# A change to a kernel

A Trainium2 kernel in Tile for eight cores. Each change is traced through the code before it is run; then its result is given, and at the end why.

## The inputs

From the reference program:

~~~python
D_MODEL = 1024
BATCH = 1
SEQ = 512
DEPTH = 2
N_META = 16
CHUNK = 64
PAD = CHUNK - N_META
N_MIXERS = 2
RMS_EPS = 1e-6
RET_HEADS = 4
RET_DK = 256
RET_DV = 512
RET_QK = RET_HEADS * RET_DK
RET_V = RET_HEADS * RET_DV
RET_IN = 2 * RET_QK + 2 * RET_V
ROPE_BASE = 10000.0
DN_HEADS = 8
DN_DK = 128
DN_DV = 256
DN_QK = DN_HEADS * DN_DK
DN_V = DN_HEADS * DN_DV
DN_CONV_CH = 2 * DN_QK + DN_V
DN_IN = DN_CONV_CH + DN_V + 2 * DN_HEADS
CONV_K = 4
FFN_HIDDEN = ((8 * D_MODEL + 3 * 256 - 1) // (3 * 256)) * 256
N_RET_LAYERS = (DEPTH + 1) // 2
N_DN_LAYERS = DEPTH // 2
kernel_name = "hybrid_retention_gated_deltanet_meta"
_drawn_inputs = setup_float32
def setup_float32(seed: int = 0) -> dict:
    key = jax.random.key(0)
    ks = jax.random.split(key, 20)
    f32 = jnp.float32
    nrm = lambda k, shape, fan_in: jax.random.normal(k, shape, f32) * (fan_in ** -0.5)
    gain = lambda k, shape: 1.0 + 0.02 * jax.random.normal(k, shape, f32)
    dt = jnp.exp(jax.random.uniform(ks[9], (N_DN_LAYERS, DN_HEADS), f32)
                 * (math.log(0.1) - math.log(0.001)) + math.log(0.001))
    return {
        "x": jax.random.normal(ks[0], (BATCH, SEQ, D_MODEL), f32),
        "meta_tokens": jax.random.normal(ks[1], (N_META, D_MODEL), f32),
        "mix_norm_w": gain(ks[2], (DEPTH, D_MODEL)),
        "ffn_norm_w": gain(ks[3], (DEPTH, D_MODEL)),
        "ret_w_in": nrm(ks[4], (N_RET_LAYERS, D_MODEL, RET_IN), D_MODEL),
        "ret_gn_w": gain(ks[5], (N_RET_LAYERS, RET_DV)),
        "ret_w_out": nrm(ks[6], (N_RET_LAYERS, RET_V, D_MODEL), RET_V),
        "dn_w_in": nrm(ks[7], (N_DN_LAYERS, D_MODEL, DN_IN), D_MODEL),
        "dn_conv_w": nrm(ks[8], (N_DN_LAYERS, CONV_K, DN_CONV_CH), CONV_K),
        "dn_a_log": jnp.log(jax.random.uniform(ks[10], (N_DN_LAYERS, DN_HEADS), f32, 1.0, 16.0)),
        "dn_dt_bias": dt + jnp.log(-jnp.expm1(-dt)),
        "dn_norm_w": gain(ks[11], (N_DN_LAYERS, DN_DV)),
        "dn_w_out": nrm(ks[12], (N_DN_LAYERS, DN_V, D_MODEL), DN_V),
        "ffn_w_gate": nrm(ks[13], (DEPTH, D_MODEL, FFN_HIDDEN), D_MODEL),
        "ffn_w_up": nrm(ks[14], (DEPTH, D_MODEL, FFN_HIDDEN), D_MODEL),
        "ffn_w_down": nrm(ks[15], (DEPTH, FFN_HIDDEN, D_MODEL), FFN_HIDDEN),
        "final_norm_w": gain(ks[16], (D_MODEL,)),
    }
def setup_float32(seed=0):
    import zlib
    import numpy as np
    out = dict(_drawn_inputs(seed))
    spreads = {}
    factors = {'ffn_norm_w': 3.005, 'ret_gn_w': 3.975, 'dn_norm_w': 6.46, 'final_norm_w': 2.86}
    for name, (base, spread) in spreads.items():
        noise = np.random.default_rng([zlib.crc32(name.encode()), seed]).standard_normal(out[name].shape)
        drawn = base * np.exp(spread * noise) if base else spread * noise
        out[name] = __import__('jax').numpy.asarray(drawn.astype(out[name].dtype))
    for name, factor in factors.items():
        out[name] = (out[name] * factor).astype(out[name].dtype)
    return out
def setup_inputs():
    return {k: jnp.asarray(v).astype(jnp.bfloat16) for k, v in setup_float32(0).items()}
~~~

## The kernel

This version passes the check below. Parts that the changes do not touch are left out, as marked.

~~~python
import ml_dtypes
import numpy as np
import concourse.bass as bass
import concourse.tile as tile
from concourse import mybir
F32 = mybir.dt.float32
BF16 = mybir.dt.bfloat16
F16 = mybir.dt.float16
ALU = mybir.AluOpType
ACT = mybir.ActivationFunctionType
AX = mybir.AxisListType
P = 128
D = 1024
NTOK = 528
C = 88
G = 3
T = 2 * C
NCH = 6
EPS = 1e-6
GROUPS = [list(range(8))]
ORDER = "404343144043040001220313030133201011102113103321032102211032212213202020231100120003031221121110002023233233210201313001002221002100211011112012022012202010201201330201010203312102311201210210120212102312132124120120220211200103302210201121112222200011110222124444444444444444440102244444204441"
def input_shard_spec():
    w8 = ("core_a", "core_b", "hbm")
    return {
        "ret_w_out": (None, None, w8),
        "dn_w_out": (None, None, w8),
        "ffn_w_down": (None, None, w8),
        "ffn_norm_w": (None, w8),
        "final_norm_w": (w8,),
        "dn_a_log": (None, w8),
        "dn_dt_bias": (None, w8),
    }
def _tables():
    f32 = np.float32
    half = 128
    inv_freq = (10000.0 ** (-np.arange(half, dtype=f32) / half)).astype(f32)
    pos = np.arange(NTOK, dtype=f32)
    ang = (inv_freq[:, None] * pos[None, :]).astype(f32)
    rope = np.concatenate([np.cos(ang), np.sin(ang)], axis=1).astype(np.float16)
    lg = np.log1p(-np.exp2(-5.0 - np.arange(4, dtype=np.float64)))
    x = np.arange(C + NTOK)[None, :] - C
    p = np.arange(C)[:, None]
    rel = x - p
    dec = np.stack(
        [np.where(rel >= 0, np.exp(lg[h] * np.maximum(rel, 0)), 0.0) / 16.0 for h in range(4)]
    ).astype(f32)
    i = np.arange(C)
    eye = np.eye(C)
    strict_u = (i[None, :] > i[:, None]).astype(f32)
    f32blob = np.zeros((P, 2 * C), f32)
    f32blob[:C, 0:C] = eye
    f32blob[:C, C:2 * C] = strict_u
    blk = lambda b: (i[:, None] // b == i[None, :] // b).astype(f32)
    b16, b32, b64, b128 = blk(16), blk(32), blk(64), np.ones((C, C))
    f16blob = np.concatenate([eye, -b16, -(b32 - b16), -(b64 - b32), -(b128 - b64)], axis=1).astype(np.float16)
    bfblob = np.concatenate([np.eye(P), np.ones((P, P))], axis=1).astype(ml_dtypes.bfloat16)
    selpair = np.zeros((8, 8), f32)
    for r in range(8):
        selpair[r, r] = 1.0
        selpair[r, r ^ 1] = 1.0
    return rope, dec, f32blob, f16blob, bfblob, selpair
def kernel(tc, ins, outs):
    nc = tc.nc
    rope_np, dec_np, f32_np, f16_np, bf_np, sel_np = _tables()
    consts = (
        nc.inline_tensor(rope_np, name="c_rope"),
        nc.inline_tensor(dec_np, name="c_dec"),
        nc.inline_tensor(f32_np, name="c_f32"),
        nc.inline_tensor(f16_np, name="c_f16"),
        nc.inline_tensor(bf_np, name="c_bf"),
        nc.inline_tensor(sel_np, name="c_sel"),
    )
    from contextlib import ExitStack
    with ExitStack() as es:
        E = mybir.EngineType
        es.enter_context(tc.manual_schedule(engines={E.PE, E.DVE, E.Activation, E.Pool}))
        _Build(tc, ins, outs, consts, es).run()
class _Clock:
    LAT = 180.0
    def __init__(self):
        self.free = {"PE": 0.0, "DVE": 0.0, "ACT": 0.0, "POOL": 0.0, "DMA": 0.0}
        self.wrote = {}
        self.last = 0.0
    @staticmethod
    def key(ap):
        return ap.tensor.name
    def send(self, src, dst, nbytes):
        go = max(self.free["POOL"], self.wrote[src][1] + self.LAT) + 50
        self.free["POOL"] = go
        self.free["DMA"] = max(self.free["DMA"], go + 370) + (nbytes * 2.85 if nbytes > 64 else 16)
        arrived = self.free["DMA"] + 350
        self.wrote[dst] = ("DMA", arrived)
        return arrived
    def load(self, after, dst, ns):
        pass
    def store(self, src, ns):
        pass
    def op(self, eng, cost, reads, writes):
        t = self.free[eng]
        for k in reads:
            e, w = self.wrote.get(k, (eng, 0.0))
            t = max(t, w if e == eng else w + self.LAT)
        end = t + cost
        self.free[eng] = end
        for k in writes:
            self.wrote[k] = (eng, end)
        self.last = max(self.last, end)
        return end
def _free(ap):
    n = 1
    for d in ap.shape[1:]:
        n *= d
    return n
class _Engine:
    def __init__(self, clk, name, eng):
        self._clk, self._name, self._eng = clk, name, eng
    def __getattr__(self, op):
        fn = getattr(self._eng, op)
        clk, name = self._clk, self._name
        def call(*args, **kw):
            aps = [a for a in list(args) + list(kw.values()) if hasattr(a, "tensor")]
            out = kw.get("out", args[0] if args else None)
            reads = [clk.key(a) for a in aps if a is not out]
            writes = [clk.key(out)] + ([clk.key(kw["accum_out"])] if "accum_out" in kw else [])
            n = _free(out) if op != "tensor_reduce" else max(_free(a) for a in aps)
            if name == "DVE":
                half = op == "tensor_tensor" and all(a.dtype in (BF16, F16) for a in aps)
                rate = {"tensor_copy": 0.26 if out.dtype == F16 else 1.05, "tensor_tensor_scan": 1.93}.get(op, 1.05)
                if op == "tensor_scalar" and out.dtype == BF16:
                    rate = 0.26
                cost = 62 + n * (0.52 if half else rate) + (60 if op == "scalar_tensor_tensor" else 0)
            elif name == "ACT":
                cost = 100 + 0.7 * n + (80 if hasattr(kw.get("scale", 1), "tensor") else 0)
            else:
                cost = 660 if kw.get("op") == ALU.pow else 90 + 2.3 * n
            clk.op(name, cost, reads, writes)
            ins_ = fn(*args, **kw)
# ... lines 138 to 141 left out
class _Build:
    def __init__(self, tc, ins, outs, consts, es):
        self.tc, self.nc, self.ins, self.out = tc, tc.nc, ins, outs[0]
        self.clk = _Clock()
        self.V = _Engine(self.clk, "DVE", tc.nc.vector)
        self.A = _Engine(self.clk, "ACT", tc.nc.scalar)
        self.Q = _Engine(self.clk, "POOL", tc.nc.gpsimd)
        self.consts, self.es = consts, es
        nc = tc.nc
        pool = lambda name, bufs, **kw: es.enter_context(tc.tile_pool(name=name, bufs=bufs, **kw))
        self.cp = pool("const", 1)
        self.wp = pool("weights", 1)
        self.rp = pool("recv", 1)
# ... lines 155 to 157 left out
        self.sm = pool("small", 4)
        self.psp = pool("psp", 6, space=bass.MemoryType.PSUM)
        self.pop = pool("pop", 1, space=bass.MemoryType.PSUM)
    def u(self, pool, shape, dt, name):
        return pool.tile(shape, dt, name=name, tag=name)
    def L(self, g, shape, dt, name, slot=None):
        return self.lane.tile(shape, dt, name=f"{name}{g}", tag=f"{slot or name}_{g}")
    def X(self, shape, dt, name, tag=None):
        return self.tmp.tile(shape, dt, name=name, tag=tag or name)
    def S(self, shape, name, dt=F32):
        return self.sm.tile(shape, dt, name=name, tag=name)
    def PS(self, shape, name, dt=F32):
        return self.psp.tile(shape, dt, name=name, tag="ps")
    def mm(self, out, lhsT, rhs, start, stop):
        per = 4 if rhs.dtype == F32 else 1
        self.clk.op(
            "PE", max(_free(out), 40) * per / 2.1 + 4, [_Clock.key(lhsT), _Clock.key(rhs)], [_Clock.key(out)]
        )
        self.nc.tensor.matmul(out, lhsT, rhs, start=start, stop=stop)
    def tp(self, out, src, ident):
        self.clk.op("PE", _free(out) / 2.1 + 4, [_Clock.key(src)], [_Clock.key(out)])
        self.nc.tensor.transpose(out, src, ident)
    def load(self):
        nc, ins, u = self.nc, self.ins, self.u
        cp, wp = self.cp, self.wp
        rope_d, dec_d, f32_d, f16_d, bf_d, sel_d = self.consts
        ld = nc.sync.dma_start
        def late(ns, **kw):
            last, key = self.clk.last_dve
            self.hold(ld(**kw), last)
            self.clk.load(key, _Clock.key(kw["out"]), ns)
        la = nc.scalar.dma_start
        xall = wp.tile([C, NCH, D], BF16, name="xall", tag="late")
        x2d = ins["x"][0]
        pid = nc.sync.partition_id()
        head = nc.sync.snap(pid // 2)
        hpar = nc.sync.snap(pid % 2)
        hid = nc.sync.snap(pid * 19 // 7 * 128)
        la(out=xall[0:16, 0, :], in_=ins["meta_tokens"][:, :])
        la(out=xall[16:C, 0, :], in_=x2d[0:72, :])
        bfc = u(cp, [P, 2 * P], BF16, "bfc")
        nc.gpsimd.dma_start(out=bfc[:], in_=bf_d[:, :])
        la(out=xall[:, 1:2, :], in_=x2d[72:160, :].rearrange("(c p) d -> p c d", p=C))
        self.ident, self.ones = bfc[:, 0:P], bfc[:, P:2 * P]
        self.xall = xall
        rows0 = u(cp, [8, P], BF16, "rows0")
        nc.gpsimd.dma_start(out=rows0[:], in_=ins["mix_norm_w"][0].rearrange("(k p) -> k p", p=P))
        self.rows0 = rows0
        wr = ins["ret_w_in"][0].rearrange("(k p) c -> p k c", p=P)
        win = {i: wp.tile([P, 8, 256], BF16, name=f"win{i}", tag=f"win{i}") for i in (0, 2, 3)}
        self.win = win
        ld(out=win[0][:], in_=wr[:, :, bass.ds(head * 256 + hpar * 1024, 256)])
        ld(out=win[2][:], in_=wr[:, :, bass.ds(pid * 256 + 2048, 256)])
        ld(out=xall[:, 2:4, :], in_=x2d[160:336, :].rearrange("(c p) d -> p c d", p=C))
        ropet = u(cp, [P, 2, NTOK], F16, "ropet")
        ld(out=ropet[:], in_=rope_d[:, :].rearrange("p (a t) -> p a t", a=2))
        ld(out=win[3][:], in_=wr[:, :, bass.ds(pid * 256 + 4096, 256)])
        ld(out=xall[:, 4:6, :], in_=x2d[336:512, :].rearrange("(c p) d -> p c d", p=C))
        self.ropet = ropet
        self.id16 = u(cp, [P, P], F16, "id16")
        self.slot = nc.vector.snap(nc.vector.partition_id() // 2 * 2)
        def load_misc():
            dect = u(cp, [C, C + NTOK], F32, "dect")
            late(657, out=dect[:], in_=dec_d[bass.ds(head, 1)].rearrange("a p x -> (a p) x"))
            self.dect = dect
            sel = u(cp, [P, 8], F32, "sel")
            late(56, out=sel[:], in_=sel_d[bass.ds(pid, 1), :].rearrange("a x -> (a x)").partition_broadcast(P))
            self.sel = sel
        def load_rows():
            rows = u(cp, [24, P], BF16, "rows")
            late(
                112, out=rows[4:6, :],
                in_=ins["ret_gn_w"][0, bass.ds(hpar * 256, 256)].rearrange("(p a) -> a p", a=2),
            )
            late(1, out=rows[0:1, :], in_=ins["mix_norm_w"][1:2, bass.ds(pid * P, P)])
            late(3, out=rows[1:3, :], in_=ins["ffn_norm_w"][:, :])
            late(1, out=rows[3:4, :], in_=ins["final_norm_w"][:].rearrange("(a p) -> a p", a=1))
            late(112, out=rows[6:8, :], in_=ins["dn_norm_w"][0].rearrange("(p a) -> a p", a=2))
            cw = ins["dn_conv_w"][0]
            for m, off in enumerate([pid * P, pid * P + 1024, pid * 256 + 2048, pid * 256 + 2048 + P]):
                late(6, out=rows[8 + 4 * m:12 + 4 * m, :], in_=cw[:, bass.ds(off, P)])
            self.rows = rows
            alog = u(cp, [P, 2], BF16, "alog")
            late(20, out=alog[:, 0:1], in_=ins["dn_a_log"][0].partition_broadcast(P))
            late(20, out=alog[:, 1:2], in_=ins["dn_dt_bias"][0].partition_broadcast(P))
            self.alog = alog
        def load_consts():
            f32c = u(cp, [P, 2 * C], F32, "f32c")
            late(273, out=f32c[:], in_=f32_d[:, :])
            f16c = u(cp, [C, 5, C], F16, "f16c")
            late(235, out=f16c[:], in_=f16_d[:, :].rearrange("p (a t) -> p a t", a=5))
            self.f16c = f16c
            self.ident32, self.strict_u = f32c[0:C, 0:C], f32c[0:C, C:2 * C]
        def load_xmine():
            xmine = u(cp, [C, NCH, P], BF16, "xmine")
            late(25, out=xmine[0:16, 0, :], in_=ins["meta_tokens"][:, bass.ds(pid * P, P)])
            late(110, out=xmine[16:C, 0, :], in_=x2d[0:72, bass.ds(pid * P, P)])
            late(
                700, out=xmine[:, 1:6, :], in_=x2d[72:512, bass.ds(pid * P, P)].rearrange("(c p) d -> p c d", p=C)
            )
            self.xmine = xmine
        self.wout, self.wgu, self.wdn = [], [], []
        def load_out(l, key, hf):
            if hf == 0:
                self.wout.append(u(wp, [P, 16, P], BF16, f"wout{l}"))
            late(
                800,
                out=self.wout[l][:, 8 * hf:8 * hf + 8, :].rearrange("p (r a) c -> p r (a c)", a=2),
                in_=ins[key][0, 1024 * hf:1024 * hf + 1024].rearrange("(r p a) c -> p r (a c)", p=P, a=2),
            )
        def load_gu(l, i):
            if i == 0:
                self.wgu.append(wp.tile([P, 8, 2, 384], BF16, name=f"wgu{l}", tag="wgu0" if l == 0 else "late"))
            src = ins["ffn_w_up" if i // 2 else "ffn_w_gate"][l].rearrange("(k p) c -> p k c", p=P)
            k = slice(4 * (i % 2), 4 * (i % 2) + 4)
            late(1190, out=self.wgu[l][:, k, i // 2, :], in_=src[:, k, bass.ds(hid, 384)])
        def load_dn(l, i):
            if i == 0:
                self.wdn.append(u(wp, [P, 8, 3, P], BF16, f"wdn{l}"))
            d = self.wdn[l]
            src = ins["ffn_w_down"][l]
            def rows(r0, n, q0, q1):
                first = 19 * r0 // 7 * P
                v = src[first:first + 384 * n]
                return v.rearrange("(r q) c -> q r c", q=384)[q0:q1]
            def pair(ns, r0, n):
                late(
                    ns,
                    out=d[:, r0:r0 + n, 0:2, :].rearrange("p r a c -> p r (a c)"),
                    in_=rows(r0, n, 0, 256).rearrange("(p a) r c -> p r a c", a=2),
                )
# ... lines 289 to 297 left out
        def load_ba():
            wba = u(wp, [P, 8, 2], BF16, "wba")
            late(450, out=wba[:, :, 0:1], in_=wd[:, :, bass.ds(pid + 6144, 1)])
            late(450, out=wba[:, :, 1:2], in_=wd[:, :, bass.ds(pid + 6152, 1)])
            self.wba = wba
        def load_dn_in(i, hf):
            if hf == 0:
                self.wdq.append(wp.tile([P, 8, 2, P], BF16, name=f"wdq{i}", tag=f"win{i}"))
# ... lines 306 to 316 left out
        def parts(key, need, n, step):
            return [(key if i == n - 1 else None, need if i == 0 else None, lambda i=i: step(i)) for i in range(n)]
# ... lines 319 to 338 left out
    def setup(self):
        nc, u, cp, rp, st = self.nc, self.u, self.cp, self.rp, self.st
        self.zb = u(cp, [P, P], BF16, "zb")
        self.V.memset(self.zb[:], 0.0)
        nh = u(cp, [P, 8], F32, "neghalf")
        self.V.memset(nh[:], -0.5)
        ph = u(cp, [P, 8], F32, "poshalf")
        self.V.memset(ph[:], 0.5)
        self.neghalf, self.poshalf = nh, ph
        self.ones32 = u(cp, [C, P], F32, "ones32")
        self.V.memset(self.ones32[:], 1.0)
        self.zeros = u(cp, [P, C], F32, "zeros")
        self.V.memset(self.zeros[:], 0.0)
        self.hres = [u(st, [P, T], F32, f"h{g}") for g in range(G)]
        self.hs = [u(st, [P, T + 2], BF16, f"hs{g}") for g in range(G)]
# ... lines 354 to 356 left out
        self.pot = [self.pop.tile([P, 512], F32, name=f"pot{i}", tag=f"pot{i}") for i in range(2)]
# ... lines 358 to 367 left out
        self.cur = sbf
        self.colw = u(cp, [P, 24], F32, "colw")
        self.colw0 = u(cp, [P, 8], F32, "colw0")
        self.cdiag = u(cp, [P, 16, P], BF16, "cdiag")
        self.rv_s = [u(rp, [C, 8, 2], F32, f"rvs{g}") for g in range(G)]
        self.rv_t = [u(rp, [P, 8, 2 * P + 2], BF16, f"rvh_{g}") for g in range(G)]
        self.rv_h = [t[:, :, 0:T + 2] for t in self.rv_t]
        self.rv_f = [u(rp, [P, 8, 3, T], BF16, f"rvf_{g}") for g in range(G)]
        self.rv_o = [t[:, :, 0:2, :] for t in self.rv_f]
        shared = [t[:] for t in self.rv_s + self.rv_t + self.rv_f]
        self.cc = self.es.enter_context(
            self.tc.collective(replica_groups=GROUPS, shared_outs=shared, sems=10 * G)
        )
        self.sem_i = 0
        self.done = {}
    def columns(self):
        nc, u, cp = self.nc, self.u, self.cp
        colw = self.colw
        ps = self.PS([P, 24], "ps_rows", BF16)
        nc.tensor.transpose(ps[:], self.rows[:], self.ident[0:24, 0:24])
        self.V.tensor_copy(colw[:], ps[:])
        self.gnh = u(cp, [P, 2], F32, "gnh")
        self.V.tensor_scalar(self.gnh[:], colw[:, 4:6], 0.5, None, op0=ALU.mult)
        self.dnh = u(cp, [P, 2], F32, "dnh")
        self.V.tensor_scalar(self.dnh[:], colw[:, 6:8], 0.5, None, op0=ALU.mult)
        nega = u(cp, [P, 1], F32, "nega")
        self.A.activation(nega[:], self.alog[:, 0:1], ACT.Exp)
        self.V.tensor_scalar(nega[:], nega[:], -1.0, None, op0=ALU.mult)
        self.nega = nega
        self.dtb = u(cp, [P, 1], F32, "dtb")
        self.V.tensor_copy(self.dtb[:], self.alog[:, 1:2])
    def conv_diag(self, half):
        for j in range(8 * half, 8 * half + 8):
            self.V.tensor_scalar(
                self.cdiag[:, j, :], self.ident, self.colw[:, 8 + j:9 + j], None, op0=ALU.mult
            )
    def gather(self, dst, src):
        s = self.cc.sems[self.sem_i]
        self.sem_i += 1
        pat = {2: "R p a -> S p R a", 3: "R p a b -> S p R a b"}[len(src.shape)]
        inc = self.cc.remote_dma_broadcast_einops(dst, src, remote_sem=s, repeat=pat)
        self.cc.wait_inc(s, inc, acquire=[dst])
        self.arrive = self.clk.send(_Clock.key(src), _Clock.key(dst), _free(src) * (2 if src.dtype == BF16 else 4))
    def flag(self, key):
        self.done[key] = 1
    def hold(self, dma, other):
        self.tc.add_manual_dep(
            dma.ins, other.ins.name,
            mybir.DependencyInfo(mybir.DependencyClass.Sync, mybir.DependencyReason.DATA),
            reason="keeps the DMA queues short while the exchanges run",
        )
    def b2(self, ap, n=C):
        return ap.unsqueeze(1).to_broadcast([C, 2, n])
    def rsqrt(self, dst, src, n, mul, eps, nm):
        t = self.S([C, n], nm + "_t")
        self.V.tensor_scalar(t[:], src, mul, eps, op0=ALU.mult, op1=ALU.add)
        self.Q.tensor_tensor(dst, t[:], self.neghalf[0:C, 0:n], op=ALU.pow)
    def diag(self, g, col):
        dg = self.L(g, [C, 2, C], BF16, "dg")
        self.V.tensor_tensor(
            dg[:], self.b2(self.ident[0:C, 0:C]), col.unsqueeze(2).to_broadcast([C, 2, C]), op=ALU.mult
        )
        return dg
    def bcast_rows(self, dg, nm):
        pb = self.PS([P, T], nm + "_pb")
        for c in range(2):
            self.mm(pb[:, c * C:(c + 1) * C], self.ones[0:C, :], dg[:, c, :], True, True)
        return pb
    def proj(self, w, xn, nm):
        ps = self.PS([P, 2, T], "pj_" + nm)
        for m in range(2):
            for k in range(8):
                self.mm(ps[:, m, :], w(k, m), xn[:, k, :], k == 0, k == 7)
            if m == 0:
                yield "go"
        return ps
    def silu2(self, ps, out):
        t = self.X([P, 2, T], BF16, "th")
        tt = t[0:ps.shape[0], 0:ps.shape[1], :] if len(ps.shape) == 3 else t[0:ps.shape[0], 0, :]
        self.A.activation(tt, ps, ACT.Tanh, scale=0.5)
        self.V.scalar_tensor_tensor(out, tt, 1.0, ps, op0=ALU.add, op1=ALU.mult)
    def squares(self, g, src):
        n = src.shape[1]
        sq = self.L(g, [P, 2, T], BF16, "sq")
        self.A.activation(sq[:, 0:n, :], src, ACT.Square)
        return sq[:, 0:n, :]
    def sq_cols(self, sq, nm):
        n = sq.shape[1]
        pc = self.PS([C, 2], "pc_" + nm)
        for c in range(2):
            for m in range(n):
                self.mm(pc[:, c:c + 1], sq[:, m, c * C:(c + 1) * C], self.ones[:, 0:1], m == 0, m == n - 1)
        return pc
    def gate_mul(self, g, po, sg, gw):
        og = self.L(g, [P, 2, T], F32, "og")
        for m in range(2):
            self.V.scalar_tensor_tensor(
                og[:, m, :], po[:, m, :], gw[:, m:m + 1], sg[:, m, :], op0=ALU.mult, op1=ALU.mult
            )
        return og
    def gate_send(self, g, og, dg):
        pb = self.bcast_rows(dg, "or")
        snd = self.L(g, [P, 2, T], BF16, "osend")
        self.V.tensor_tensor(
            snd[:], og[:], pb[:].unsqueeze(1).to_broadcast([P, 2, T]), op=ALU.mult
        )
        self.gather(self.rv_o[g], snd[:])
    def out_psum(self, i):
        self.last_pot = i % 2
        return self.pot[i % 2][:, 0:2 * T].rearrange("p (m t) -> p m t", m=2)
    def pulses(self):
        while True:
            for _ in range(4):
                self.nc.tensor.matmul(self.pot[1 - self.last_pot][:, 384:512], self.zb[:], self.zb[:], start=True, stop=True)
            yield
    def wait_for(self, key):
        while key not in self.done:
            yield "poll"
    def x_scale(self, g):
        ss = self.S([C, 2], "ss0")
        for c in range(2):
            junk = self.cdiag[0:C, 8 * c:8 * c + 8, :].rearrange("p a b -> p (a b)")
            self.A.activation(junk, self.xall[:, 2 * g + c, :], ACT.Square, accum_out=ss[:, c:c + 1])
        s = self.L(g, [C, 2], F32, "s0")
        self.rsqrt(s[:], ss[:], 2, 1.0 / D, EPS, "n0")
        return s, self.L(g, [C, 2, C], BF16, "xdg")
    def x_diag(self, s, dg):
        self.V.tensor_tensor(
            dg[:], self.b2(self.ident[0:C, 0:C]), s[:].unsqueeze(2).to_broadcast([C, 2, C]), op=ALU.mult
        )
    def x_cols(self, g, right):
        xn = self.L(g, [P, 8, T], BF16, "xn")
        for hf in range(2):
            for c in range(2):
                pt = self.PS([P, 4, C], "pt")
                for k in range(4):
                    kk = 4 * hf + k
                    self.mm(pt[:, k, :], self.xall[:, 2 * g + c, kk * P:(kk + 1) * P], right(c), True, True)
                if (g, hf, c) == (0, 0, 0):
                    ps = self.PS([P, 8], "ps_rows0", BF16)
                    self.tp(ps[:], self.rows0[:], self.ident[0:8, 0:8])
                    self.V.tensor_copy(self.colw0[:], ps[:])
                self.V.tensor_tensor(
                    xn[:, 4 * hf:4 * hf + 4, c * C:(c + 1) * C], pt[:],
                    self.colw0[:, 4 * hf:4 * hf + 4].unsqueeze(2).to_broadcast([P, 4, C]), op=ALU.mult,
                )
        if g == G - 1:
            self.flag("xall")
        return xn
    def rope(self, x, dst, g):
        cs = self.ropet[:, 0, g * T:(g + 1) * T].unsqueeze(1).to_broadcast([P, 2, T])
        sn = self.ropet[:, 1, g * T:(g + 1) * T].unsqueeze(1).to_broadcast([P, 2, T])
        a = self.X([P, 2, T], F16, "ra", "fat")
        b = self.X([P, 2, T], F16, "rb", "fas")
        self.V.tensor_tensor(a[:], x[:], cs, op=ALU.mult)
        self.V.tensor_tensor(b[:], x[:], sn, op=ALU.mult)
        self.V.tensor_tensor(dst[:, 0, :], a[:, 0, :], b[:, 1, :], op=ALU.subtract)
        self.V.tensor_tensor(dst[:, 1, :], a[:, 1, :], b[:, 0, :], op=ALU.add)
    def stage_a0(self, g):
        nc, win, qkr, vall = self.nc, self.win, self.qkr, self.vall
        raw = g == 0
        yield ("at", [3300, 7900, 11300][g])
        if raw:
            xn = self.x_cols(g, lambda c: self.ident[0:C, 0:C])
            s, dg = self.x_scale(g)
        else:
            s, dg = self.x_scale(g)
            self.x_diag(s, dg)
            yield
            xn = self.x_cols(g, lambda c: dg[:, c, :])
        yield ("at", 5300)
        pq = (yield from self.proj(lambda k, m: win[0][:, k, m * P:(m + 1) * P], xn, "q"))
        if raw:
            self.x_diag(s, dg)
            pb = self.bcast_rows(dg, "xb")
            sb = self.L(g, [P, T], F32, "sb", "eg")
            self.A.copy(sb[:], pb[:])
            row = sb[:].unsqueeze(1).to_broadcast([P, 2, T])
        rx = self.X([P, 2, T], F16, "rx", "n2")
        if raw:
            self.V.tensor_tensor(rx[:], pq[:], row, op=ALU.mult)
        else:
            self.A.copy(rx[:], pq[:])
        snd = self.L(g, [P, 2, T], BF16, "osend")
# ... lines 552 to 592 left out
        for p in range(g + 1):
            ps_ = self.PS([C, 2, T], "sc")
            lo = [C if p == g else 0, 0]
            for s_ in range(2):
                jc = 2 * p + 1 - s_
# ... lines 598 to 604 left out
            if p == g:
                for s_ in range(2):
# ... lines 607 to 609 left out
                    )
            else:
                mk = bass.AP(
                    tensor=self.dect[:].tensor, offset=self.dect[:, base:base + T].offset,
                    ap=[list(self.dect[:].ap[0]), [C, 2], [1, T]],
# ... lines 615 to 620 left out
        for m in range(2):
            for p, s_ in order:
                jc = 2 * p + 1 - s_
                lo = C if p == g and s_ == 0 else 0
                self.mm(
                    po[:, m, lo:], vall[:, jc, m::2], stt[p][:, s_, lo:], (p, s_) == order[0], (p, s_) == order[-1]
                )
        sq = self.squares(g, po)
        self.flag("columns")
        yield
        yield from self.wait_for("colw")
        pc = self.sq_cols(sq, "o0")
        cs = self.S([C, 2], "ocs")
        self.V.tensor_copy(cs[:], pc[:])
        self.gather(self.rv_s[g][:], cs[:])
        og = self.gate_mul(g, po, sg, self.gnh)
        yield
        tm = self.S([C, 8, 2], "otm")
        self.V.tensor_tensor(
            tm[:], self.rv_s[g][:], self.sel[0:C, :].unsqueeze(2).to_broadcast([C, 8, 2]), op=ALU.mult
        )
        tot = self.S([C, 2], "otot")
        self.V.tensor_reduce(tot[:], tm[:].rearrange("p r c -> p c r"), axis=AX.X, op=ALU.add)
        r = self.S([C, 2], "orr")
        self.rsqrt(r[:], tot[:], 2, 1.0 / 512, EPS, "on")
        dg = self.diag(g, r[:])
        yield
        self.gate_send(g, og, dg)
        yield
    def post_out(self, g, pm):
        hres = self.hres[g]
        self.V.tensor_tensor(hres[:], pm[:], hres[:], op=ALU.add)
        hw = self.X([P, T], BF16, "hw", "t2")
        self.A.activation(hw[:], hres[:], ACT.Copy, scale=self.colw[:, 3:4])
        sq = self.squares(g, hres[:].unsqueeze(1))
        yield
        pt = self.PS([C, 2, P], "pto", BF16)
        for c in range(2):
            self.tp(pt[:, c, :], hw[:, c * C:(c + 1) * C], self.ident)
        pc = self.sq_cols(sq, "h")
        snd = self.L(g, [C, 2 * P + 2], BF16, "tsend", "nt")
        self.A.copy(snd[:, 0:2 * P], pt[:].rearrange("p a b -> p (a b)"))
        self.V.tensor_copy(snd[:, 2 * P:], pc[:])
        self.gather(self.rv_t[g][0:C], snd[:])
        yield
    def post(self, g, pm, wcol, e):
        nc, hres, snd = self.nc, self.hres, self.hs[g]
        self.V.tensor_tensor(hres[g][:], pm[:], hres[g][:], op=ALU.add)
        sq = self.squares(g, hres[g][:].unsqueeze(1))
        self.A.activation(snd[:, 0:T], hres[g][:], ACT.Copy, scale=wcol)
        yield
        pc = self.sq_cols(sq, "h")
        self.V.tensor_copy(snd[0:C, T:T + 2], pc[:])
        self.gather(self.rv_h[g], snd[:])
    def scale_col(self, parts):
        tot = self.S([C, 2], "ntot")
        self.V.tensor_reduce(tot[:], parts.rearrange("p r c -> p c r"), axis=AX.X, op=ALU.add)
        s = self.S([C, 2], "ns")
        self.rsqrt(s[:], tot[:], 2, 1.0 / D, EPS, "nn")
        return s
    def norm_in(self, g, e):
        s = self.scale_col(self.rv_h[g][0:C, :, T:T + 2])
        dg = self.diag(g, s[:])
        yield
        pb = self.bcast_rows(dg, "nb")
        sb = self.X([P, T], BF16, "sb")
        self.A.copy(sb[:], pb[:])
        xn = self.L(g, [P, 8, T], BF16, "xn")
        self.V.tensor_tensor(
            xn[:], self.rv_h[g][:, :, 0:T], sb[:].unsqueeze(1).to_broadcast([P, 8, T]), op=ALU.mult
        )
        yield
        return xn
    def stage_b(self, l, g):
        nc = self.nc
        yield from self.wait_for(("wout", l))
        yield from self.wait_for("xmine")
        if l == 0:
            hp = self.PS([P, T], "hp", BF16)
            for c in range(2):
                self.tp(hp[:, c * C:(c + 1) * C], self.xmine[:, 2 * g + c, :], self.ident[0:C, 0:C])
            self.A.copy(self.hres[g][:], hp[:])
        pm = self.PS([P, T], "pmb")
        for k in range(16):
            self.mm(pm[:], self.wout[l][:, k, :], self.rv_o[g][:, k // 2, k % 2, :], k == 0, k == 15)
            if k == 7:
                yield "go"
        yield from self.post(g, pm, self.colw[:, 1 + l:2 + l], 2 * l)
        yield
    def gate_half(self, g, pg, sb, name):
        p, n = pg.shape[0], _free(pg) // T
        shape = [p, n, T]
        row = sb[0:p, :].unsqueeze(1).to_broadcast(shape)
        gs = self.L(g, shape, BF16, name + "g", "cvv")
        self.V.tensor_tensor(gs[:], pg, row, op=ALU.mult)
        th = self.X(shape, BF16, name + "t")
        self.A.activation(th[:], gs[:], ACT.Tanh, scale=0.5)
        sg = self.X(shape, BF16, name + "s")
        self.A.activation(sg[:], th[:], ACT.Copy, scale=0.5, bias=0.5)
        return gs, sg, row
    def stage_c(self, l, g):
        yield from self.wait_for(("wgu", l))
        w, hd, rv = self.wgu[l], self.hd[g], self.rv_h[g]
        xr = rv[:, :, 0:T]
        s = self.scale_col(rv[0:C, :, T:T + 2])
        dg = self.diag(g, s[:])
        pg = (yield from self.proj(lambda k, m: w[:, k, 0, m:256:2], xr, "fg"))
        yield "go"
        pb = self.bcast_rows(dg, "nb")
        sb = self.L(g, [P, T], F32, "sb", "eg")
        self.A.copy(sb[:], pb[:])
        pu = (yield from self.proj(lambda k, m: w[:, k, 1, m:256:2], xr, "fu"))
        gs, sg, row = self.gate_half(g, pg[:], sb, "fa")
        us = self.L(g, [P, 2, T], BF16, "us", "cqk")
        self.V.tensor_tensor(us[:], pu[:], row, op=ALU.mult)
        self.V.tensor_tensor(gs[:], gs[:], sg[:], op=ALU.mult)
        self.V.tensor_tensor(hd[:, 0:2, :], gs[:], us[:], op=ALU.mult)
        yield "go"
# ... lines 739 to 744 left out
        n2 = self.X([P, 2, T], BF16, "n2")
        self.V.tensor_tensor(n2[:], p2[:], sb[:].unsqueeze(1).to_broadcast([P, 2, T]), op=ALU.mult)
        t2 = self.X([P, T], BF16, "t2")
        self.A.activation(t2[:], n2[:, 0, :], ACT.Tanh, scale=0.5)
# ... lines 749 to 755 left out
    def stage_d(self, l, g):
        yield from self.wait_for(("wdn", l))
        pm = self.PS([P, T], "pmd")
        tiles = [(r, m) for r in range(8) for m in range(2 if r in (0, 3) else 3)]
        for i, (r, m) in enumerate(tiles):
            self.mm(pm[:], self.wdn[l][:, r, m, :], self.rv_f[g][:, r, m, :], i == 0, i == 21)
            if i in (7, 14):
                yield "go"
        if l == 1:
            yield from self.post_out(g, pm)
            return
        yield from self.post(g, pm, self.colw[:, 0:1], 1)
        yield
    def stage_a1(self, g):
        nc, L, S, PS, b2, mm = self.nc, self.L, self.S, self.PS, self.b2, self.mm
        wdq, cin = self.wdq, self.cin
        xn = yield from self.norm_in(g, 1)
        for key in (("wdq", 0), ("wdq", 1), ("wdq", 2), "wba", "consts"):
            yield from self.wait_for(key)
        p0 = (yield from self.proj(lambda k, m: wdq[0][:, k, m, :], xn, "qk"))
# ... lines 776 to 808 left out
        vv = L(g, [P, 2, T], BF16, "cvv")
        def conv(pr, dst):
            pcv = PS([P, 2, T], "pcv")
            for m in range(2):
                for t in range(4):
                    j = 2 * pr + m
                    mm(pcv[:, m, :], self.cdiag[:, 4 * j + t, :], cin[:, j, g * T + t:g * T + t + T], t == 0, t == 3)
            self.silu2(pcv[:], dst[:])
# ... lines 817 to 869 left out
        nn = L(g, [C, 2, C], F16, "nn")
        self.A.copy(nn[:], ptn[:])
        def masked(eng, src, k, nm):
            o = L(g, [C, 2, C], F16, "mk_" + nm)
            eng.tensor_tensor(o[:], src, b2(self.f16c[:, k, :]), op=ALU.mult)
            return o
# ... lines 876 to 892 left out
        def square(a, at, i):
            pp = PS([C, 2, 2, C], "pp")
            for c in range(2):
                mm(pp[:, c, 0, :], at(c), a(c), True, True)
                mm(pp[:, c, 1, :], a(c), at(c), True, True)
            pn = L(g, [C, 2, 2, C], F16, f"pn{i}")
            self.A.copy(pn[:], pp[:])
            return pn
        def grow(lt, rhs, add, slot, both=True):
            y, x = add
            py = PS([C, 2, C], "py")
# ... lines 904 to 958 left out
        for c in range(2):
# ... lines 960 to 968 left out
            nb = self.X([P, 256], BF16, "sbf")
            for dst in (nb, self.s32):
                self.V.scalar_tensor_tensor(
                    dst[:], self.s32[:], eg[:, c, C - 1:C], pst[:], op0=ALU.mult, op1=ALU.add
                )
            for m in range(2):
# ... lines 975 to 982 left out
        yield "go"
        pc = self.sq_cols(sq, "o1")
        e1 = S([C, 2], "e1")
        self.V.tensor_scalar(e1[:], ssq[:, 0, :], EPS * 128.0, None, op0=ALU.mult)
        self.V.scalar_tensor_tensor(e1[:], pc[:], 1.0 / 256, e1[:], op0=ALU.mult, op1=ALU.add)
        r = S([C, 2], "r1")
        self.Q.tensor_tensor(r[:], e1[:], self.neghalf[0:C, 0:2], op=ALU.pow)
        dg = self.diag(g, r[:])
        yield
        self.gate_send(g, og, dg)
        yield
    def stage_out(self, g):
        nc, out = self.nc, self.out
        rv = self.rv_t[g]
        s = self.scale_col(rv[0:C, :, 2 * P:])
        yield "go"
        for c in range(2):
            ch = 2 * g + c
            ob = self.L(g, [C, 8, P], BF16, f"ob{c}", ["xn", "osend"][c])
            self.V.tensor_scalar(ob[:], rv[0:C, :, c * P:(c + 1) * P], s[:, c:c + 1], None, op0=ALU.mult)
            self.clk.store(_Clock.key(ob[:]), 524)
            if ch == 0:
                nc.sync.dma_start(out=out[0, 0:72, :], in_=ob[16:C].rearrange("p a b -> p (a b)"))
            else:
                o0 = ch * C - 16
                nc.sync.dma_start(out=out[0, o0:o0 + C, :], in_=ob[:].rearrange("p a b -> p (a b)"))
        yield
    def group(self, g):
        yield
        yield from self.stage_a0(g)
        for l in range(2):
            if l == 1:
                yield from self.stage_a1(g)
            yield from self.stage_b(l, g)
            yield from self.stage_c(l, g)
            yield from self.stage_d(l, g)
        yield from self.stage_out(g)
    def side(self):
# ... lines 1021 to 1026 left out
        self.columns()
        self.flag("colw")
        for key, need, step in self.late_loads:
            yield "go"
# ... lines 1031 to 1063 left out
~~~

## The check

Each version is built for the chip and then run in the instruction-level simulator with its race detector on. The run must end, and the outputs must be finite and agree with the reference within bounds. A version can fail by a data race, a semaphore race, a deadlock, NaN or inf, wrong values, a read of memory that it has not written, or a refusal by the build. The simulator fills memory that was never written with NaN and refuses most reads of bytes that still belong to an earlier tile. Tile gives a tile its slot at its first write; tiles of one tag take their slots in the order in which the code first writes them, while other ready work may be reordered; a deadlock over slots is found when the kernel is built. The race detector takes semaphore waits and drains, with what follows from them, as order. Queue order serves between TensorE's matmuls and transposes, except in the row-tile case below; on another engine it does not order a compute instruction's write after an earlier compute instruction's read, whatever the distance. It also counts as data races, when nothing orders them, two engines on one PSUM bank and 32-partition quadrant, reads included; two matmuls from different row tiles of one tiling mode into one bank and quadrant; and two Pool instructions in which different Q7 cores both read or both write the same 16 partitions, the cores being counted from each operand's start partition. A wait on an engine's compute instruction covers its earlier compute instructions. Most reads of SBUF or PSUM bytes last written under another tensor's name are refused, padding included.

## Change 1, to the kernel above

~~~diff
--- before.py
+++ after.py
@@ -1,3 +1,4 @@
+import math
 import ml_dtypes
 import numpy as np
 import concourse.bass as bass
@@ -53,22 +54,17 @@
     blk = lambda b: (i[:, None] // b == i[None, :] // b).astype(f32)
     b16, b32, b64, b128 = blk(16), blk(32), blk(64), np.ones((C, C))
     f16blob = np.concatenate([eye, -b16, -(b32 - b16), -(b64 - b32), -(b128 - b64)], axis=1).astype(np.float16)
-    bfblob = np.concatenate([np.eye(P), np.ones((P, P))], axis=1).astype(ml_dtypes.bfloat16)
-    selpair = np.zeros((8, 8), f32)
-    for r in range(8):
-        selpair[r, r] = 1.0
-        selpair[r, r ^ 1] = 1.0
-    return rope, dec, f32blob, f16blob, bfblob, selpair
+    bfblob = np.concatenate([np.eye(P), np.ones((P, P)), 32.0 * np.eye(P)], axis=1).astype(ml_dtypes.bfloat16)
+    return rope, dec, f32blob, f16blob, bfblob
 def kernel(tc, ins, outs):
     nc = tc.nc
-    rope_np, dec_np, f32_np, f16_np, bf_np, sel_np = _tables()
+    rope_np, dec_np, f32_np, f16_np, bf_np = _tables()
     consts = (
         nc.inline_tensor(rope_np, name="c_rope"),
         nc.inline_tensor(dec_np, name="c_dec"),
         nc.inline_tensor(f32_np, name="c_f32"),
         nc.inline_tensor(f16_np, name="c_f16"),
         nc.inline_tensor(bf_np, name="c_bf"),
-        nc.inline_tensor(sel_np, name="c_sel"),
     )
     from contextlib import ExitStack
     with ExitStack() as es:
@@ -180,7 +176,7 @@
     def load(self):
         nc, ins, u = self.nc, self.ins, self.u
         cp, wp = self.cp, self.wp
-        rope_d, dec_d, f32_d, f16_d, bf_d, sel_d = self.consts
+        rope_d, dec_d, f32_d, f16_d, bf_d = self.consts
         ld = nc.sync.dma_start
         def late(ns, **kw):
             last, key = self.clk.last_dve
@@ -195,10 +191,10 @@
         hid = nc.sync.snap(pid * 19 // 7 * 128)
         la(out=xall[0:16, 0, :], in_=ins["meta_tokens"][:, :])
         la(out=xall[16:C, 0, :], in_=x2d[0:72, :])
-        bfc = u(cp, [P, 2 * P], BF16, "bfc")
+        bfc = u(cp, [P, 3 * P], BF16, "bfc")
         nc.gpsimd.dma_start(out=bfc[:], in_=bf_d[:, :])
         la(out=xall[:, 1:2, :], in_=x2d[72:160, :].rearrange("(c p) d -> p c d", p=C))
-        self.ident, self.ones = bfc[:, 0:P], bfc[:, P:2 * P]
+        self.ident, self.ones, self.ident_x32 = bfc[:, 0:P], bfc[:, P:2 * P], bfc[:, 2 * P:3 * P]
         self.xall = xall
         rows0 = u(cp, [8, P], BF16, "rows0")
         nc.gpsimd.dma_start(out=rows0[:], in_=ins["mix_norm_w"][0].rearrange("(k p) -> k p", p=P))
@@ -220,9 +216,6 @@
             dect = u(cp, [C, C + NTOK], F32, "dect")
             late(657, out=dect[:], in_=dec_d[bass.ds(head, 1)].rearrange("a p x -> (a p) x"))
             self.dect = dect
-            sel = u(cp, [P, 8], F32, "sel")
-            late(56, out=sel[:], in_=sel_d[bass.ds(pid, 1), :].rearrange("a x -> (a x)").partition_broadcast(P))
-            self.sel = sel
         def load_rows():
             rows = u(cp, [24, P], BF16, "rows")
             late(
@@ -387,7 +380,7 @@
         nc.tensor.transpose(ps[:], self.rows[:], self.ident[0:24, 0:24])
         self.V.tensor_copy(colw[:], ps[:])
         self.gnh = u(cp, [P, 2], F32, "gnh")
-        self.V.tensor_scalar(self.gnh[:], colw[:, 4:6], 0.5, None, op0=ALU.mult)
+        self.V.tensor_scalar(self.gnh[:], colw[:, 4:6], 0.5 * math.sqrt(512.0), None, op0=ALU.mult)
         self.dnh = u(cp, [P, 2], F32, "dnh")
         self.V.tensor_scalar(self.dnh[:], colw[:, 6:8], 0.5, None, op0=ALU.mult)
         nega = u(cp, [P, 1], F32, "nega")
@@ -418,14 +411,15 @@
         )
     def b2(self, ap, n=C):
         return ap.unsqueeze(1).to_broadcast([C, 2, n])
-    def rsqrt(self, dst, src, n, mul, eps, nm):
-        t = self.S([C, n], nm + "_t")
-        self.V.tensor_scalar(t[:], src, mul, eps, op0=ALU.mult, op1=ALU.add)
-        self.Q.tensor_tensor(dst, t[:], self.neghalf[0:C, 0:n], op=ALU.pow)
-    def diag(self, g, col):
+    def rsqrt32(self, dst, src):
+        self.Q.scalar_tensor_tensor(
+            dst, src, EPS * D, self.neghalf[0:C, 0:2], op0=ALU.add, op1=ALU.pow
+        )
+    def diag(self, g, col, ident=None):
         dg = self.L(g, [C, 2, C], BF16, "dg")
+        ident = self.ident if ident is None else ident
         self.V.tensor_tensor(
-            dg[:], self.b2(self.ident[0:C, 0:C]), col.unsqueeze(2).to_broadcast([C, 2, C]), op=ALU.mult
+            dg[:], self.b2(ident[0:C, 0:C]), col.unsqueeze(2).to_broadcast([C, 2, C]), op=ALU.mult
         )
         return dg
     def bcast_rows(self, dg, nm):
@@ -489,11 +483,11 @@
             junk = self.cdiag[0:C, 8 * c:8 * c + 8, :].rearrange("p a b -> p (a b)")
             self.A.activation(junk, self.xall[:, 2 * g + c, :], ACT.Square, accum_out=ss[:, c:c + 1])
         s = self.L(g, [C, 2], F32, "s0")
-        self.rsqrt(s[:], ss[:], 2, 1.0 / D, EPS, "n0")
+        self.rsqrt32(s[:], ss[:])
         return s, self.L(g, [C, 2, C], BF16, "xdg")
     def x_diag(self, s, dg):
         self.V.tensor_tensor(
-            dg[:], self.b2(self.ident[0:C, 0:C]), s[:].unsqueeze(2).to_broadcast([C, 2, C]), op=ALU.mult
+            dg[:], self.b2(self.ident_x32[0:C, 0:C]), s[:].unsqueeze(2).to_broadcast([C, 2, C]), op=ALU.mult
         )
     def x_cols(self, g, right):
         xn = self.L(g, [P, 8, T], BF16, "xn")
@@ -635,14 +629,13 @@
         self.gather(self.rv_s[g][:], cs[:])
         og = self.gate_mul(g, po, sg, self.gnh)
         yield
-        tm = self.S([C, 8, 2], "otm")
-        self.V.tensor_tensor(
-            tm[:], self.rv_s[g][:], self.sel[0:C, :].unsqueeze(2).to_broadcast([C, 8, 2]), op=ALU.mult
+        tot = self.S([C, 2], "otot")
+        pair = self.rv_s[g][:, bass.ds(self.slot, 2), :]
+        self.V.scalar_tensor_tensor(
+            tot[:], pair[:, 0, :], 512.0 * EPS, pair[:, 1, :], op0=ALU.add, op1=ALU.add
         )
-        tot = self.S([C, 2], "otot")
-        self.V.tensor_reduce(tot[:], tm[:].rearrange("p r c -> p c r"), axis=AX.X, op=ALU.add)
         r = self.S([C, 2], "orr")
-        self.rsqrt(r[:], tot[:], 2, 1.0 / 512, EPS, "on")
+        self.Q.tensor_tensor(r[:], tot[:], self.neghalf[0:C, 0:2], op=ALU.pow)
         dg = self.diag(g, r[:])
         yield
         self.gate_send(g, og, dg)
@@ -676,11 +669,11 @@
         tot = self.S([C, 2], "ntot")
         self.V.tensor_reduce(tot[:], parts.rearrange("p r c -> p c r"), axis=AX.X, op=ALU.add)
         s = self.S([C, 2], "ns")
-        self.rsqrt(s[:], tot[:], 2, 1.0 / D, EPS, "nn")
+        self.rsqrt32(s[:], tot[:])
         return s
     def norm_in(self, g, e):
         s = self.scale_col(self.rv_h[g][0:C, :, T:T + 2])
-        dg = self.diag(g, s[:])
+        dg = self.diag(g, s[:], self.ident_x32)
         yield
         pb = self.bcast_rows(dg, "nb")
         sb = self.X([P, T], BF16, "sb")
@@ -723,7 +716,7 @@
         w, hd, rv = self.wgu[l], self.hd[g], self.rv_h[g]
         xr = rv[:, :, 0:T]
         s = self.scale_col(rv[0:C, :, T:T + 2])
-        dg = self.diag(g, s[:])
+        dg = self.diag(g, s[:], self.ident_x32)
         pg = (yield from self.proj(lambda k, m: w[:, k, 0, m:256:2], xr, "fg"))
         yield "go"
         pb = self.bcast_rows(dg, "nb")
@@ -999,7 +992,7 @@
         for c in range(2):
             ch = 2 * g + c
             ob = self.L(g, [C, 8, P], BF16, f"ob{c}", ["xn", "osend"][c])
-            self.V.tensor_scalar(ob[:], rv[0:C, :, c * P:(c + 1) * P], s[:, c:c + 1], None, op0=ALU.mult)
+            self.V.tensor_scalar(ob[:], rv[0:C, :, c * P:(c + 1) * P], s[:, c:c + 1], 32.0, op0=ALU.mult, op1=ALU.mult)
             self.clk.store(_Clock.key(ob[:]), 524)
             if ch == 0:
                 nc.sync.dma_start(out=out[0, 0:72, :], in_=ob[16:C].rearrange("p a b -> p (a b)"))
~~~

### Trace

1. Hunks in order.
   - `import math` is added. `bfblob` grows from [128,256] to [128,384] with `32.0 * np.eye(P)`. `selpair` and the sixth constant go.
   - `consts` and its unpacking in `load` drop from six names to five.
   - `bfc` becomes [P, 3P] BF16, and `self.ident_x32` names columns 256..383.
   - The `sel` tile and its `late` load leave `load_misc`.
   - `gnh` is scaled by `0.5 * math.sqrt(512.0)`.
   - `rsqrt` (DVE, then Pool) becomes `rsqrt32`, one Pool `scalar_tensor_tensor`. `diag` takes an optional `ident`.
   - `x_scale`, `x_diag`, `scale_col`, `norm_in` and `stage_c` move to the new scaling. `stage_out` multiplies by 32.0.
   - In `stage_a0`, the `sel` multiply and reduce become one DVE `scalar_tensor_tensor` over `bass.ds(self.slot, 2)`, and the Pool pow reads `tot`.

2. Constants. `_tables` returns five values, and both unpackings take five. The DMA `out=bfc[:], in_=bf_d[:, :]` is [128,384] on both sides, so every column of `ident_x32` is written under the name `bfc` before its reads, which depend on that load. 32.0 is exact in bf16. The shapes agree.

3. Space. `bfc` adds 256 bytes per partition. Gone are `sel` (32 bytes of data), four buffers of `otm` (64 bytes each, 256 in all) and four buffers each of `n0_t`, `on_t` and `nn_t`. The total falls.

4. Algebra of the D norms. The old form was (ss/1024 + eps)^-0.5. The new form is (ss + 1024 eps)^-0.5, which is the old value over sqrt(1024) = 32. Does each printed consumer restore the 32?
   - `x_diag` uses `ident_x32`.
   - `norm_in` and `stage_c` pass `self.ident_x32`.
   - `stage_out` has `s[:, c:c+1], 32.0, op0=ALU.mult, op1=ALU.mult`.
   - `scale_col` is called only from these last three in the printed code, so each printed consumer is matched. Powers of two also leave the bf16 rounding unchanged.

5. Algebra of the retention norm. `tot` is a + 512 eps + b, and its -0.5 power is the old r over sqrt(512). `gate_mul` multiplies by `gnh`, now larger by sqrt(512). `og` is F32, and `diag(g, r[:])` takes the plain identity. The product is unchanged apart from rounding. `stage_a1` uses `dnh` and `e1` with the plain identity, and neither changes.

6. Which slots are summed? Row pid of the old selector picked pid and pid^1. `self.slot` is pid // 2 * 2: pid 0 gives 0 and 1, pid 3 gives 2 and 3, pid 7 gives 6 and 7. The sets are identical. The largest start is 6, and 6 + 2 = 8 fits the dimension of `rv_s` [C,8,2]. The value is snapped on `nc.vector`, the engine that runs the instruction, so no foreign register is read.

7. Arrival of those bytes. `gather` does `self.cc.wait_inc(s, inc, acquire=[dst])` with `dst` the whole `self.rv_s[g][:]`. The new read touches the same tensor after that call, in the DVE instruction that takes the place of the first reader. The old wait therefore moves to this instruction, and all eight senders' rows are covered by the increment. The receive protocol gains no second reader on another engine.

8. DVE operand legality. Both inputs are SBUF F32 starting at partition 0, so they share a quadrant. The Trainium skill's VectorE page ties its hang to an instruction whose two SBUF inputs start in different quadrants, which is absent here. Shapes are [88,2] throughout, and the immediate is fp32. The Pool pow that follows reads `tot` across engines, which Tile orders by semaphore.

9. The Pool instruction. `dst`, `src` and `neghalf[0:C, 0:2]` are [88,2] F32.
   - `src` is `ss0` or `ntot`, both small-pool SBUF tiles, so the skill's ban on GpSimd touching PSUM is kept.
   - All operands start at partition 0, so core k handles the same 16 partitions of each.
   - Is `scalar_tensor_tensor` with op1 `pow` accepted on Pool? `tensor_tensor` with `pow` already runs there, and the (in0, scalar, in1) argument order matches the DVE uses. The Trainium skill does not say whether this form is refused, and no printed line shows a refusal. This stays the main build risk.

10. Removed DVE step. `rsqrt` had a DVE op between `tot` and Pool. Now Pool reads `ntot` directly, and in `x_scale` it reads `ss`, written by ACT through `accum_out`. Tile tracks both writers. With four buffers per small tag, a later DVE write to `ntot` waits on a Pool read that stands earlier in emission order. The PE, DVE, Activation and Pool queues follow that order, so the wait points backwards and no slot cycle forms.

11. The clock model. `kw.get("op") == ALU.pow` misses `op1`, so the modelled Pool cost is 90 + 4.6 rather than 660. Data reads are guarded by `wait_for` or by tile dependencies. How the clock drives `run` is left out.

12. Remaining names. Could an omitted line still use `self.rsqrt`, `self.sel`, or the raw `s` of group 0? Part of `stage_a0` is left out, and there group 0 projects V from an unscaled `xn`. If that V were scaled directly by `s`, it would be 32 times too small. The printed lines show only `x_diag` using `s`, so no fault follows from them.

13. Weighing. No race, unwritten read or arithmetic slip was found. The riskiest new access is the dynamic pair read of `rv_s`, closed by `acquire=[dst]` over the whole buffer and the bound 6 + 2 = 8. What stays open is the Pool form of the instruction and unseen uses of `s`. The forecast is a pass, with a build refusal and then wrong values as the alternatives.

Verdict before the run: it passes the check (chance of passing: 66 in 100).

### Result

The version was refused by the build.

~~~text
ValueError: I-265: Engine Pool is invalid for TensorScalarPtr instruction. Must be DVE. A scalar_tensor_tensor runs only on the Vector engine (DVE), and the compiler refuses the program. Use nc.vector.scalar_tensor_tensor
~~~

## Trying a fix

The message refuses a `scalar_tensor_tensor` on Pool, lowered to TensorScalarPtr. Step 9 left that form open. Change 1 set it off in `rsqrt32`, the only printed `self.Q.scalar_tensor_tensor`; the others run through `self.V`. The repair can add 1024 eps on DVE and keep the power in a Pool `tensor_tensor`, the form the passing kernel used. Mending the helper covers both callers, `x_scale` and `scale_col`. The returned `s` of `x_scale` is also 32 times smaller, while the left-out lines of `stage_a0` are unchanged. Group 0 has an unscaled `xn`, so its V is likely scaled by `s` there. As the DVE step is there anyway, it multiplies by 1/D in `x_scale`, and `x_diag` takes the plain identity.

~~~diff
--- before.py
+++ after.py
@@ -412,8 +412,8 @@
     def b2(self, ap, n=C):
         return ap.unsqueeze(1).to_broadcast([C, 2, n])
-    def rsqrt32(self, dst, src):
-        self.Q.scalar_tensor_tensor(
-            dst, src, EPS * D, self.neghalf[0:C, 0:2], op0=ALU.add, op1=ALU.pow
-        )
+    def rsqrt32(self, dst, src, mul=1.0):
+        t = self.S([C, 2], "r32_t")
+        self.V.tensor_scalar(t[:], src, mul, EPS * D * mul, op0=ALU.mult, op1=ALU.add)
+        self.Q.tensor_tensor(dst, t[:], self.neghalf[0:C, 0:2], op=ALU.pow)
     def diag(self, g, col, ident=None):
         dg = self.L(g, [C, 2, C], BF16, "dg")
@@ -484,9 +484,9 @@
             self.A.activation(junk, self.xall[:, 2 * g + c, :], ACT.Square, accum_out=ss[:, c:c + 1])
         s = self.L(g, [C, 2], F32, "s0")
-        self.rsqrt32(s[:], ss[:])
+        self.rsqrt32(s[:], ss[:], 1.0 / D)
         return s, self.L(g, [C, 2, C], BF16, "xdg")
     def x_diag(self, s, dg):
         self.V.tensor_tensor(
-            dg[:], self.b2(self.ident_x32[0:C, 0:C]), s[:].unsqueeze(2).to_broadcast([C, 2, C]), op=ALU.mult
+            dg[:], self.b2(self.ident[0:C, 0:C]), s[:].unsqueeze(2).to_broadcast([C, 2, C]), op=ALU.mult
         )
     def x_cols(self, g, right):
~~~

Both instructions are forms that the passing kernel built on these engines. The new tag `r32_t` has four small buffers, fewer than the removed `n0_t`, `nn_t` and `on_t` together, and each is read by the next Pool instruction. Group scales from `x_scale` equal the old ones, and `scale_col` keeps its factor 32 downstream. The dynamic pair read of `rv_s` and unseen callers of `rsqrt` or `sel` remain as risks, so a pass is likely but not sure. Chance of passing: 84 in 100.

The patched version passed the check.

The run confirms that the Pool refusal is gone and that the outputs agree with the reference; the patched version was not run on a chip. The patch cures the fault but gives up the fused Pool instruction and, in `x_scale` and `x_diag`, the new scaling. That second part rests on a guess at left-out lines of `stage_a0`, that V is scaled by `s`.

## Why change 1 failed

The rule that decides the case comes from the build's message: a `scalar_tensor_tensor` may be placed only on the Vector engine, whatever its two operators are. Before the change, `rsqrt` kept within it: `self.V.tensor_scalar` applied the scale and eps on DVE, and Pool ran only a `tensor_tensor` with `pow`, which has no place for the added eps.

On a chip. The build refuses this version, so no program exists and nothing reaches a chip.

The trace in hindsight. Step 9 reached the right instruction and called it the main build risk, but did not settle it. It argued from `tensor_tensor` with `pow` already running on Pool, and from the argument order matching the DVE uses. An operator accepted in one instruction says nothing about another instruction on that engine. The absence of a printed refusal did not show that the form is allowed. Step 13 left the Pool form open, yet it forecast a pass and named the `rv_s` read as the riskiest new access.

The printed code gave a warning, though not the rule itself. Every other visible `scalar_tensor_tensor` goes through `self.V`, while the printed `self.Q` calls in the passing kernel are `tensor_tensor` with `pow`. In the printed code this was the first use of that form on Pool.

Step 12 raised a possible direct use of `s` for V in group 0.

To carry over. When a change puts a new kind of instruction on Pool, for example by fusing a DVE step into a Pool step, check that the instruction itself, not just its operator, is allowed on Pool. `scalar_tensor_tensor` is accepted only on DVE, although Pool takes `tensor_tensor` with `pow`.
